# A change to a kernel

A Trainium2 kernel in Tile. Each change is traced through the code before it is run; then its result is given, and at the end why.

## The inputs

From the reference program:

~~~python
D_MODEL = 1024
BATCH = 1
SEQ = 1024
DEPTH = 2
N_EVEN = (DEPTH + 1) // 2
N_ODD = DEPTH // 2
A_WIDTH = D_MODEL // 2
A_EXPAND = 128
A_HEADS = A_WIDTH // A_EXPAND
A_DK = A_EXPAND
A_DV = A_WIDTH // A_HEADS
A_CHUNK = 64
B_WIDTH = D_MODEL - A_WIDTH
B_GROUPS = 4
B_GROUP_DIM = B_WIDTH // B_GROUPS
B_CHUNK = 128
C_HEADS = 16
C_HEAD_DIM = D_MODEL // C_HEADS
C_ROT_DIM = C_HEAD_DIM // 4
ROPE_THETA = 500000.0
C_BRANCHES = ((128, 1), (512, 4), (2048, 16))
C_BLOCK = 128
D_FF = 4 * D_MODEL
EPS = 1e-6
EVEN_IN = 4 * A_WIDTH + 2 * B_WIDTH
ODD_IN = 3 * D_MODEL
kernel_name = "hybrid_hgrn2_gmlp_dilated_attn"
F32 = jnp.float32
_drawn_inputs = setup_inputs
def setup_inputs(seed: int = 0) -> dict:
    key = jax.random.key(seed)
    ks = jax.random.split(key, 20)
    def nrm(k, shape, scale):
        return jax.random.normal(k, shape, F32) * scale
    def gain(k, shape):
        return 1.0 + 0.05 * jax.random.normal(k, shape, F32)
    return {
        'x': nrm(ks[0], (BATCH, SEQ, D_MODEL), 1.0),
        'positions': jnp.broadcast_to(jnp.arange(SEQ, dtype=jnp.int32), (BATCH, SEQ)),
        'norm_mix_pre': gain(ks[1], (DEPTH, D_MODEL)),
        'norm_mix_post': gain(ks[2], (DEPTH, D_MODEL)),
        'norm_ffn_pre': gain(ks[3], (DEPTH, D_MODEL)),
        'norm_ffn_post': gain(ks[4], (DEPTH, D_MODEL)),
        'w_in_even': nrm(ks[5], (N_EVEN, D_MODEL, EVEN_IN), D_MODEL ** -0.5),
        'lb_table': nrm(ks[6], (DEPTH + 1, A_WIDTH), 0.5),
        'a_norm': gain(ks[7], (N_EVEN, A_WIDTH)),
        'b_ln_g': gain(ks[8], (N_EVEN, B_WIDTH)),
        'b_ln_b': nrm(ks[9], (N_EVEN, B_WIDTH), 0.02),
        'b_ws': nrm(ks[10], (N_EVEN, B_GROUPS, B_CHUNK, B_CHUNK), B_CHUNK ** -0.5),
        'b_bias': 1.0 + nrm(ks[11], (N_EVEN, B_GROUPS, B_CHUNK), 0.1),
        'w_out_even': nrm(ks[12], (N_EVEN, A_WIDTH + B_WIDTH, D_MODEL), (A_WIDTH + B_WIDTH) ** -0.5),
        'w_in_odd': nrm(ks[13], (N_ODD, D_MODEL, ODD_IN), D_MODEL ** -0.5),
        'w_out_odd': nrm(ks[14], (N_ODD, D_MODEL, D_MODEL), D_MODEL ** -0.5),
        'w_ff1': nrm(ks[15], (DEPTH, D_MODEL, D_FF), D_MODEL ** -0.5),
        'w_ff2': nrm(ks[16], (DEPTH, D_FF, D_MODEL), D_FF ** -0.5),
    }
def setup_inputs(seed=0):
    import zlib
    import numpy as np
    out = dict(_drawn_inputs(seed))
    spreads = {}
    factors = {'lb_table': 3.307, 'a_norm': 2.676, 'b_ln_g': 3.73, 'b_ln_b': 8.0}
    for name, (base, spread) in spreads.items():
        noise = np.random.default_rng([zlib.crc32(name.encode()), seed]).standard_normal(out[name].shape)
        drawn = base * np.exp(spread * noise) if base else spread * noise
        out[name] = __import__('jax').numpy.asarray(drawn.astype(out[name].dtype))
    for name, factor in factors.items():
        out[name] = (out[name] * factor).astype(out[name].dtype)
    return out
~~~

## The kernel

This version passes the check below. Parts that the changes do not touch are left out, as marked.

~~~python
from contextlib import ExitStack
import concourse.bass as bass
import concourse.tile as tile
from concourse import mybir
F32 = mybir.dt.float32
F32R = mybir.dt.float32r
I32 = mybir.dt.int32
U8 = mybir.dt.uint8
AF = mybir.ActivationFunctionType
OP = mybir.AluOpType
PSUM = bass.MemoryType.PSUM
DRAM = bass.MemoryType.DRAM
P = 128
D = 1024
S = 1024
NT = S // P
NK = D // P
FF = 4096
EPS = 1e-6
WPN = 12288
ROPE_INV = [500000.0 ** (-j / 8.0) for j in range(8)]
LN2_8 = 8.0 * 0.6931471805599453
LN3_8 = 8.0 * 1.0986122886681098
GELU_C = 0.044715
GELU_S = 0.7978845608028654
NEG = -1.0e30
class Trunk:
    def __init__(self, ctx, tc, a, out):
        self.tc, self.nc, self.a, self.out = tc, tc.nc, a, out
        self.ctx = ctx
        nc = self.nc
        self.cp = ctx.enter_context(tc.tile_pool(name="const", bufs=1))
        self.rawp = ctx.enter_context(tc.tile_pool(name="raw", bufs=3))
        self.ps = ctx.enter_context(tc.tile_pool(name="ps", bufs=1, space=PSUM))
        self.dp = ctx.enter_context(tc.tile_pool(name="dram", bufs=1, space=DRAM))
        self.smp = ctx.enter_context(tc.tile_pool(name="small", bufs=6))
        self.HT = self.cp.tile([P, 2, NK, S], F32R, name="HT")
        self.WP = self.cp.tile([P, WPN], F32R, name="WP")
        self.wpos, self.wn, self.wlive = 0, 0, {}
        self.x1 = self.dp.tile([S, D], F32, name="x1")
        self.x2 = self.dp.tile([S, D], F32, name="x2")
        self.x3 = self.dp.tile([S, D], F32, name="x3")
        self.oTd = self.dp.tile([D, S], F32, name="oTd")
        self.late = []
    def after(self, n, fn):
        self.late.append([n, fn])
    def tick(self):
        run = []
        for e in self.late:
            e[0] -= 1
            if e[0] <= 0:
                run.append(e)
        for e in run:
            self.late.remove(e)
            e[1]()
    def flush(self):
        while self.late:
            self.tick()
    def mm_bank(self):
        return self.ps.tile([P, 512], F32, name="mm", tag="mm", bufs=3)
    def tr_bank(self, dt=F32):
        return self.ps.tile([P, 512], dt, name="tr", tag="tr", bufs=2)
    def a_bank(self):
        return self.ps.tile([P, 512], F32, name="pa", tag="pa", bufs=2)
    def b_bank(self):
        return self.ps.tile([P, 512], F32, name="pb", tag="pb", bufs=1)
    def small(self, n=1, dt=F32, nm="s"):
        return self.smp.tile([P, n], dt, name=f"{nm}{n}", tag=f"{nm}{n}")
    def walloc(self, n):
        al = 1536 if n % 1024 else 1024
        first = -(-self.wpos // al)
        for i in range(WPN // al):
            s = (first + i) * al % WPN
            e = s + n
            if not any(a < e and s < b for a, b in self.wlive.values()):
                break
        else:
            raise AssertionError("no room for weights")
        r = self.WP[:, s:e]
        self.wn += 1
        self.wlive[self.wn] = (s, e)
        self.wpos = e
        return r, self.wn
    def wfree(self, *ws):
        for w in ws:
            for key in w[1]:
                del self.wlive[key]
    def load_piece(self, hi, lo, srcs, n):
        nc = self.nc
        raw = self.rawp.tile([P, 512], F32, name="raw", tag="raw")[:, :n]
        m = n // len(srcs)
        for i, src in enumerate(srcs):
            nc.sync.dma_start(raw[:, i * m:(i + 1) * m], src)
        nc.scalar.activation(hi, raw, AF.Copy)
        nc.vector.tensor_tensor(lo, raw, hi.bitcast(F32), op=OP.subtract)
    def load_cols(self, w, segs, width, ks=range(0, NK, 2), buf=None):
        res = self.load_cols_lazy(w, segs, width, ks, buf)
        for _ in res[2]:
            pass
        return res
# ... lines 101 to 126 left out
    def load_rows(self, w, r0):
        res, keys = [], []
        for c in range(0, D, 512):
            b, key = self.walloc(1024)
            self.load_piece(b[:, :512], b[:, 512:], [w[r0:r0 + P, c:c + 512]], 512)
            res.append((b[:, :512], b[:, 512:]))
            keys.append(key)
        return res, keys
    def mm3(self, out, lh, ll, rh, rl, start, stop):
        nc = self.nc
        nc.tensor.matmul(out, lh, rh, start=start, stop=False)
        nc.tensor.matmul(out, lh, rl, start=False, stop=False)
        nc.tensor.matmul(out, ll, rh, start=False, stop=stop)
    def gemm_nat(self, t, w, c0, width, o=None):
        if o is None:
            o = self.mm_bank()[:, :width]
        ts = slice(t * P, (t + 1) * P)
        for k in range(NK):
            self.mm3(o, self.HT[:, 0, k, ts], self.HT[:, 1, k, ts],
                     w[0][k][0][:, c0:c0 + width], w[0][k][1][:, c0:c0 + width], k == 0, k == NK - 1)
        return o
    def gemm_tr(self, half, w, c0):
        bank = self.mm_bank()
        ts = slice(half * 512, half * 512 + 512)
        for k in range(NK):
            self.mm3(bank, w[0][k][0][:, c0:c0 + P], w[0][k][1][:, c0:c0 + P],
                     self.HT[:, 0, k, ts], self.HT[:, 1, k, ts], k == 0, k == NK - 1)
        return bank
    def rstd(self, ss, n, eps, dim):
        V = self.nc.vector
        t = self.small(n, nm="rt")
        V.tensor_scalar(t, ss, 1.0 / dim, eps, op0=OP.mult, op1=OP.add)
        i = self.small(n, I32, nm="ri")
        V.tensor_scalar(i, t.bitcast(I32), 1, None, op0=OP.logical_shift_right)
        y = self.small(n, I32, nm="rj")
        V.tensor_scalar(y, i, -1.0, float(0x5f3759df), op0=OP.mult, op1=OP.add)
        return self.newton(t, y.bitcast(F32), n, 3)
    def rstd_act(self, ss, n, eps, dim):
        t = self.small(n, nm="rt")
        self.nc.vector.tensor_scalar(t, ss, 1.0 / dim, eps, op0=OP.mult, op1=OP.add)
        y = self.small(n, nm="ry")
        self.nc.scalar.activation(y, t, AF.Abs_reciprocal_sqrt)
        return self.newton(t, y, n, 1)
    def newton(self, t, y, n, steps):
        V = self.nc.vector
        for _ in range(steps):
            z = self.small(n, nm="rz")
            if n == 1:
                V.tensor_scalar(z, t, y, y, op0=OP.mult, op1=OP.mult)
            else:
                V.tensor_tensor(z, y, y, op=OP.mult)
                V.tensor_tensor(z, z, t, op=OP.mult)
            V.tensor_scalar(z, z, -0.5, 1.5, op0=OP.mult, op1=OP.add)
            y2 = self.small(n, nm="rw")
            V.tensor_tensor(y2, y, z, op=OP.mult)
            y = y2
        return y
    def to_HT(self, t, parts):
        nc = self.nc
        ts = slice(t * P, (t + 1) * P)
        for b in range(2):
            tr = self.tr_bank()
            for j in range(4):
                nc.tensor.transpose(tr[:, j * P:(j + 1) * P], parts[4 * b + j], self.ident)
            tv = tr.rearrange("p (k t) -> p k t", k=4)
            hi = self.HT[:, 0, 4 * b:4 * b + 4, ts]
            nc.scalar.activation(hi, tv, AF.Copy)
            nc.vector.tensor_tensor(self.HT[:, 1, 4 * b:4 * b + 4, ts], tv, hi.bitcast(F32), op=OP.subtract)
    def prenorm(self, x, h, g):
        nc = self.nc
        ss = self.small(nm="ss")
        nc.scalar.activation(h, x, AF.Square, accum_out=ss)
        r = self.rstd_act(ss, 1, EPS, D)
        nc.vector.scalar_tensor_tensor(h, x, r, g, op0=OP.mult, op1=OP.mult)
    def h_to_HT(self, t, h):
        self.to_HT(t, [h[:, k * P:(k + 1) * P] for k in range(NK)])
    def row(self, pool, src, n, tag):
        r = pool.tile([P, n], F32, name=tag, tag=tag, bufs=1)
        self.nc.sync.dma_start(r, bass.AP(tensor=src.tensor, offset=src.offset, ap=[[0, P], [1, n]]))
        return r
    def consts(self):
        nc, cp = self.nc, self.cp
        self.ident = cp.tile([P, P], F32, name="ident")
        self.identr = cp.tile([P, P], F32R, name="identr")
        with ExitStack() as c:
            tp = c.enter_context(self.tc.tile_pool(name="tmpc", bufs=1, reuse_waits="tile"))
            d = tp.tile([P, P], I32, name="d")
            nc.gpsimd.iota(d, pattern=[[1, P]], base=0, channel_multiplier=-1)
            df = tp.tile([P, P], F32, name="df")
            nc.vector.tensor_copy(df, d)
            nc.vector.tensor_scalar(self.ident, df, 0.0, None, op0=OP.is_equal)
            nc.vector.tensor_scalar(self.identr, df, 0.0, None, op0=OP.is_equal)
    def rope_tables(self, tp):
        nc = self.nc
        pos = tp.tile([8, P], I32, name="pos")
        nc.sync.dma_start(pos, self.a["positions"].rearrange("o (t p) -> (o t) p", p=P))
        posf = tp.tile([8, P], F32, name="posf")
# ... lines 224 to 226 left out
        pc = tp.tile([P, 8], F32, name="pc")
        nc.vector.tensor_copy(pc, pt[:, :8])
        inv = tp.tile([P, 8], F32, name="inv")
        for j in range(8):
            nc.vector.memset(inv[:, j:j + 1], ROPE_INV[j])
        ang = tp.tile([P, 8, 8], F32, name="ang")
        nc.vector.tensor_tensor(ang, pc[:, :, None].to_broadcast([P, 8, 8]),
                                inv[:, None, :].to_broadcast([P, 8, 8]), op=OP.mult)
        n = tp.tile([P, 8, 8], F32, name="nrot")
# ... lines 236 to 242 left out
        ab = tp.tile([P, 8, 8], F32, name="ab")
# ... lines 244 to 246 left out
        self.cos2 = self.cp.tile([P, 8, 16], F32, name="cos2")
        self.sin2 = self.cp.tile([P, 8, 16], F32, name="sin2")
# ... lines 249 to 252 left out
    def consts0(self, pool):
        nc, a = self.nc, self.a
        with ExitStack() as c:
            tp = c.enter_context(self.tc.tile_pool(name="tmp0", bufs=1, reuse_waits="tile"))
            lt = tp.tile([12, P], F32, name="lt")
# ... lines 258 to 260 left out
            lb = tp.tile([P, 3, 4], F32, name="lb")
            nc.vector.tensor_copy(lb.rearrange("p d h -> p (d h)"), lp[:, :12])
            mx = tp.tile([P, 4], F32, name="lmx")
# ... lines 264 to 271 left out
            self.fc1 = pool.tile([P, 4], F32, name="fc1")
            self.fc0 = pool.tile([P, 4], F32, name="fc0")
            nc.vector.tensor_scalar(self.fc1, mx, -0.5, 0.5, op0=OP.mult, op1=OP.add)
            nc.vector.tensor_tensor(self.fc0, mx, self.fc1, op=OP.add)
            si = tp.tile([P, P], I32, name="si")
            ti = tp.tile([P, P], I32, name="ti")
            nc.gpsimd.iota(si, pattern=[[0, P]], base=0, channel_multiplier=1)
            nc.gpsimd.iota(ti, pattern=[[1, P]], base=0, channel_multiplier=0)
            xi = tp.tile([P, P], I32, name="xi")
            nc.vector.tensor_tensor(xi, si, ti, op=OP.bitwise_xor)
            xf = tp.tile([P, P], F32, name="xf")
            nc.vector.tensor_copy(xf, xi)
            gt = tp.tile([P, P], F32, name="gt")
            nc.vector.tensor_tensor(gt, ti, si, op=OP.is_gt)
            self.masks = pool.tile([P, 8, P], U8, name="masks")
            gs = []
            for l in range(7):
                g = tp.tile([P, P], F32, name=f"g{l}")
# ... lines 290 to 297 left out
            ge = tp.tile([P, P], F32, name="ge")
            nc.vector.tensor_tensor(ge, gt, self.ident, op=OP.add)
            nc.vector.tensor_scalar(ge, ge, 0.5, None, op0=OP.mult)
            self.wsT = pool.tile([P, 4, P], F32, name="wsT")
            ws = tp.tile([P, 4, P], F32, name="ws")
# ... lines 303 to 308 left out
            bs = tp.tile([4, P], F32, name="bs")
# ... lines 310 to 312 left out
            self.bsT = pool.tile([P, 4], F32, name="bsT")
# ... lines 314 to 318 left out
    def layer0_mix(self):
# ... lines 320 to 322 left out
        with ExitStack() as c:
            pl = c.enter_context(tc.tile_pool(name="l0", bufs=1, reuse_waits="tile"))
            oa = pl.tile([P, NT, 512], F32, name="oa")
            ob = pl.tile([P, NT, 512], F32, name="ob")
            plc = c.enter_context(tc.tile_pool(name="l0c", bufs=1, reuse_waits="tile"))
            with ExitStack() as c2:
                pn = c2.enter_context(tc.tile_pool(name="n0", bufs=2, reuse_waits="tile"))
                g = self.row(pn, a["norm_mix_pre"][0], D, "gpre")
                for t in range(NT):
                    x = pn.tile([P, D], F32, name="x")
                    nc.sync.dma_start(x, a["x"][0, t * P:(t + 1) * P, :])
                    h = pn.tile([P, D], F32, name="h")
# ... lines 335 to 339 left out
            with ExitStack() as c3:
                self.rope_tables(c3.enter_context(tc.tile_pool(name="tmpr", bufs=1, reuse_waits="tile")))
            pl2 = c.enter_context(tc.tile_pool(name="l0b", bufs=1, reuse_waits="tile"))
# ... lines 343 to 363 left out
            for n, (kind, c0) in enumerate(blocks):
# ... lines 365 to 371 left out
                for t in range(NT):
                    x = self.gemm_nat(t, cur, 0, 256)
                    if kind == "b":
                        if half == 0:
                            sums[t] = pl2.tile([P, 2], F32, name="bsum", tag="bsum", bufs=NT)
# ... lines 377 to 380 left out
                    elif kind == "u":
                        u = pl2.tile([P, 256], F32, name="u", tag="u", bufs=2)
                        self.gelu2(pl2, u, x)
                        nc.gpsimd.tensor_tensor(ob[:, t, cs], ob[:, t, cs], u, op=OP.mult)
                    else:
                        if half == 0:
                            self.onorm(pl2, oa[:, t])
                        th = pl2.tile([P, 256], F32, name="th", tag="th", bufs=2)
                        nc.scalar.activation(th, x, AF.Tanh, scale=0.5)
                        nc.vector.scalar_tensor_tensor(th, th, 1.0, x, op0=OP.add, op1=OP.mult)
                        nc.gpsimd.tensor_tensor(oa[:, t, cs], oa[:, t, cs], th, op=OP.mult)
                        if half == 1:
                            self.after(2, lambda t=t: self.to_HT(
                                t, [oa[:, t, k * P:(k + 1) * P] for k in range(4)] +
                                [ob[:, t, k * P:(k + 1) * P] for k in range(4)]))
# ... lines 396 to 398 left out
    def gelu2(self, pool, out, x, accum=None):
        nc = self.nc
        n = x.shape[-1]
        z = pool.tile([P, n], F32, name="gz", tag="gz", bufs=2)
        nc.scalar.activation(z, x, AF.Square)
        nc.vector.scalar_tensor_tensor(z, z, 1.0 / GELU_C, x, op0=OP.add, op1=OP.mult)
        nc.scalar.activation(z, z, AF.Tanh, scale=GELU_S * GELU_C)
        nc.vector.scalar_tensor_tensor(out, z, 1.0, x, op0=OP.add, op1=OP.mult, accum_out=accum)
    def gmlp_norm(self, pool, o, sums):
        nc = self.nc
        mu = self.small(nm="mu")
        nc.vector.tensor_tensor(mu, sums[:, 0:1], sums[:, 1:2], op=OP.add)
        nc.vector.tensor_scalar(mu, mu, -1.0 / 512, None, op0=OP.mult)
        vn = pool.tile([P, 512], F32, name="vn", tag="vn", bufs=3)
        ss = self.small(nm="ss")
        nc.scalar.activation(vn, o, AF.Square, bias=mu, accum_out=ss)
        r = self.rstd(ss, 1, 4.0 * EPS, 512)
        nc.vector.tensor_scalar(vn, o, mu, r, op0=OP.add, op1=OP.mult)
        nc.gpsimd.tensor_tensor(vn, vn, self.lng, op=OP.mult)
        nc.gpsimd.tensor_tensor(vn, vn, self.lnb, op=OP.add)
        return vn
    def gmlp_mix(self, o, vn):
        nc = self.nc
        tr = self.tr_bank()
        for g in range(4):
            nc.tensor.matmul(tr[:, g * P:(g + 1) * P], self.wsT[:, g], vn[:, g * P:(g + 1) * P],
                             start=True, stop=True)
        nc.vector.tensor_tensor(o.rearrange("p (g c) -> p g c", g=4), tr.rearrange("p (g c) -> p g c", g=4),
                                self.bsT[:, :, None].to_broadcast([P, 4, P]), op=OP.add)
    def onorm(self, pool, o):
        nc = self.nc
        ss = self.small(4, nm="ss")
        junk = pool.tile([P, 512], F32, name="vn", tag="vn", bufs=3)
        for h in range(4):
            nc.scalar.activation(junk[:, h * P:(h + 1) * P], o[:, h * P:(h + 1) * P], AF.Square,
                                 accum_out=ss[:, h:h + 1])
        r = self.rstd(ss, 4, EPS, P)
        ov = o.rearrange("p (h v) -> p h v", h=4)
        nc.vector.tensor_tensor(ov, ov, r[:, :, None].to_broadcast([P, 4, P]), op=OP.mult)
        nc.gpsimd.tensor_tensor(o, o, self.anr, op=OP.mult)
    def hgrn(self, pool, h, b, fps, qps, oa, state):
        nc = self.nc
        hs = slice(h * P, (h + 1) * P)
        F = pool.tile([P, 512], F32, name="hf", tag="hf", bufs=2)
        K = pool.tile([P, 512], F32, name="hk", tag="hk", bufs=2)
        Q = pool.tile([P, 512], F32, name="hq", tag="hq", bufs=2)
        A = pool.tile([P, 512], F32, name="hA", tag="hA", bufs=2)
        tot = pool.tile([P, 512], F32, name="htot", tag="htot", bufs=2)
        nc.gpsimd.memset(A, 0.0)
        nc.scalar.activation(F, fps, AF.Tanh, scale=0.5)
        nc.vector.tensor_scalar(F, F, self.fc1[:, h:h + 1], self.fc0[:, h:h + 1], op0=OP.mult, op1=OP.add)
        nc.vector.tensor_scalar(K, F, -1.0, 1.0, op0=OP.mult, op1=OP.add)
        nc.scalar.activation(Q, qps, AF.Tanh, scale=0.5)
        nc.vector.scalar_tensor_tensor(Q, Q, 1.0, qps, op0=OP.add, op1=OP.mult)
        def scores(level):
            pa = self.a_bank()
            for c in range(4):
                cs = slice(c * P, (c + 1) * P)
                nc.tensor.matmul(pa[:, cs], K[:, cs], Q[:, cs], start=True, stop=True)
            nc.vector.copy_predicated(A.rearrange("p (c t) -> p c t", c=4),
                                      self.masks[:, level][:, None, :].to_broadcast([P, 4, P]),
                                      pa.rearrange("p (c t) -> p c t", c=4))
# ... lines 461 to 476 left out
        tr = self.tr_bank()
# ... lines 478 to 480 left out
        Kn = pool.tile([P, 512], F32, name="hkn", tag="hkn", bufs=2)
        nc.scalar.activation(Kn, tr, AF.Copy)
        po = self.b_bank()
        for c in range(4):
# ... lines 485 to 489 left out
            if 4 * b + c < NT - 1:
                st = self.tr_bank()
                nc.tensor.matmul(st[:, :P], Kn[:, cs], v, start=True, stop=True)
                new = pool.tile([P, P], F32, name="hst", tag="hst", bufs=3)
# ... lines 494 to 500 left out
    def attn_mask(self, pool):
        G = self.nc.gpsimd
        self.maskd = self.dp.tile([P, S], F32, name="maskd")
        n = 256
        for c0 in range(0, S, n):
            x = pool.tile([P, D], F32, name="x", tag="x")
# ... lines 507 to 515 left out
            G.tensor_tensor(M, M, t, op=OP.add)
            G.tensor_scalar(M, M, -1.0, 0.0, op0=OP.add, op1=OP.max)
            self.nc.vector.tensor_scalar(e, d, 15, None, op0=OP.bitwise_and)
            G.tensor_scalar(t, e, 0, None, op0=OP.is_equal)
# ... lines 520 to 526 left out
            G.tensor_tensor(t, t, u, op=OP.add)
            G.dma_start(self.maskd[:, c0:c0 + n], t)
    def load_pair(self, w, p, ks=range(0, NK, 2)):
        return self.load_cols_lazy(w, [x * D + p * P for x in range(3)], P, ks)
    def layer1_mix(self):
        nc, a, tc = self.nc, self.a, self.tc
        with ExitStack() as c:
            pl = c.enter_context(tc.tile_pool(name="l1", bufs=2, reuse_waits="tile"))
            self.M = pl.tile([P, S], F32, name="amask", bufs=1)
            nc.sync.dma_start(self.M, self.maskd)
            self.QT, self.KT, self.VT = {}, {}, {}
            self.ready = -1
            gemm = self.qkv_stream(pl)
            busy = True
            for need in self.attn_stream(pl):
                while self.ready < need:
                    next(gemm)
                if busy:
                    busy = next(gemm, None) is not None
            assert not busy
    def qkv_stream(self, pl):
        w = self.a["w_in_odd"][0]
        wcur = self.wnext
        late = []
        for g in range(8 * NT):
            p, t = divmod(g, NT)
            if t == 0:
                self.KT[p] = pl.tile([P, 3, S], F32R, name="KT")
                self.VT[p] = pl.tile([P, NT, 2, P], F32R, name="VT")
                if p < 7:
                    wnext = self.load_pair(w, p + 1)
                else:
                    wnext = self.load_cols_lazy(self.a["w_out_odd"][0], [0], 256)
            o = self.mm_bank()[:, :384]
            ts = slice(t * P, (t + 1) * P)
            for k in range(NK):
                self.mm3(o, self.HT[:, 0, k, ts], self.HT[:, 1, k, ts], *wcur[0][k], k == 0, k == NK - 1)
                if k % 4 == 1:
                    next(wnext[2], None)
                if k == 4:
                    if late:
                        late.pop()()
                yield True
            late.append(self.qkv(pl, g, o))
            if t == NT - 1:
                self.wfree(wcur)
                wcur = wnext
        for _ in range(4):
            yield True
        late.pop()()
        self.wout = [wcur, self.load_cols(self.a["w_out_odd"][0], [256], 256)]
    def qkv(self, pl, g, o):
        nc = self.nc
        p, t = divmod(g, NT)
        VT, KT = self.VT[p], self.KT[p]
        nat = pl.tile([P, 4, 64], F32, name="nat")
        nc.scalar.activation(nat.rearrange("p a b -> p (a b)"), o[:, :256], AF.Copy)
        v = o[:, 256:384].rearrange("p (h d) -> p h d", h=2)
        nc.scalar.activation(VT[:, t, :, 0:64], v, AF.Copy)
        nc.vector.tensor_tensor(VT[:, t, :, 64:128], v, VT[:, t, :, 0:64].bitcast(F32), op=OP.subtract)
        ra = pl.tile([P, 4, 16], F32, name="ra")
        rb = pl.tile([P, 4, 16], F32, name="rb")
        G = nc.gpsimd
        G.tensor_tensor(ra, nat[:, :, 0:16], self.cos2[:, t][:, None, :].to_broadcast([P, 4, 16]), op=OP.mult)
        G.tensor_tensor(rb[:, :, 0:8], nat[:, :, 8:16], self.sin2[:, t, 0:8][:, None, :].to_broadcast([P, 4, 8]), op=OP.mult)
        G.tensor_tensor(rb[:, :, 8:16], nat[:, :, 0:8], self.sin2[:, t, 8:16][:, None, :].to_broadcast([P, 4, 8]), op=OP.mult)
        G.tensor_tensor(nat[:, :, 0:16], ra, rb, op=OP.add)
        SQ = pl.tile([P, 4, 64], F32R, name="SQ")
        SK = pl.tile([P, 2, 2, 64], F32R, name="SK")
        SL = pl.tile([P, 2, 64], F32R, name="SL")
        qn, kn = nat[:, 0:2], nat[:, 2:4]
        nc.scalar.activation(SQ[:, 0::3], qn, AF.Copy)
        nc.vector.tensor_tensor(SQ[:, 1:3], qn, SQ[:, 0::3].bitcast(F32), op=OP.subtract)
        nc.scalar.activation(SK[:, :, 0], kn, AF.Copy)
        nc.scalar.activation(SK[:, :, 1], kn, AF.Copy)
        nc.vector.tensor_tensor(SL, kn, SK[:, :, 0].bitcast(F32), op=OP.subtract)
        def turn():
            QT = pl.tile([P, 2, P], F32R, name="QT", bufs=4)
            tr = self.tr_bank(F32R)
            for x in range(2):
                nc.tensor.transpose(tr[:, x * P:(x + 1) * P], SQ[:, 2 * x:2 * x + 2].rearrange("p a b -> p (a b)"), self.identr)
            nc.scalar.activation(QT.rearrange("p a b -> p (a b)"), tr[:, :256], AF.Copy)
            tr = self.tr_bank(F32R)
            for x in range(2):
                nc.tensor.transpose(tr[:, x * P:(x + 1) * P], SK[:, x].rearrange("p a b -> p (a b)"), self.identr)
            nc.tensor.transpose(tr[:, 2 * P:3 * P], SL.rearrange("p a b -> p (a b)"), self.identr)
            nc.scalar.activation(KT[:, :, t * P:(t + 1) * P], tr[:, :384].rearrange("p (a b) -> p a b", a=3), AF.Copy)
            self.QT[g] = QT
            self.ready = g
        return turn
    def attn_stream(self, pl):
        units = [(p, m, x) for p in range(8) for m in range(4) for x in range(2)]
        prev = None
        for u in units + [None]:
            if u:
                p, m, x = u
                if x == 0:
                    oT = pl.tile([P, 256], F32, name="oT")
                ps = []
                for i in (2 * m, 2 * m + 1):
                    yield from self.scores(pl, p, i, x, ps)
            if prev:
                yield from self.values(pl, *prev)
            if u:
                prev = (p, m, x, ps, oT)
    def scores(self, pl, p, i, x, ps):
        nc = self.nc
        n = P * (i + 1)
        m0 = P * (NT - 1 - i)
        g = p * NT + i
        yield g
        Pt = pl.tile([P, S], F32, name="P", bufs=4)
        mx = self.small(2, nm="mx")
        half = slice(64 * x, 64 * x + 64)
        for c0 in range(0, n, 512):
            c1 = min(n, c0 + 512)
            if c0:
                yield g
            pa = self.a_bank()
            nc.tensor.matmul(pa[:, :c1 - c0], self.QT[g][:, x], self.KT[p][:, x, c0:c1], start=True, stop=False)
            nc.tensor.matmul(pa[:, :c1 - c0], self.QT[g][half, x], self.KT[p][half, 2, c0:c1], start=False, stop=True)
            nc.vector.tensor_tensor_reduce(out=Pt[:, c0:c1], in0=pa[:, :c1 - c0], in1=self.M[:, m0 + c0:m0 + c1],
                                           op0=OP.add, op1=OP.max, scale=1.0, scalar=-3.0e38,
                                           accum_out=mx[:, c0 // 512:c0 // 512 + 1])
        nm = self.small(nm="nm")
        if n > 512:
            nc.vector.tensor_tensor(nm, mx[:, 0:1], mx[:, 1:2], op=OP.max)
            nc.vector.tensor_scalar(nm, nm, -0.125, None, op0=OP.mult)
        else:
            nc.vector.tensor_scalar(nm, mx[:, 0:1], -0.125, None, op0=OP.mult)
        den = self.small(nm="den")
        nc.scalar.activation(Pt[:, :n], Pt[:, :n], AF.Exp, bias=nm, scale=0.125, accum_out=den)
        rd = self.small(nm="rd")
        nc.vector.reciprocal(rd, den)
        nc.vector.tensor_scalar(Pt[:, :n], Pt[:, :n], rd, None, op0=OP.mult)
        ps.append(Pt)
    def values(self, pl, p, m, x, Ps, oT):
        nc = self.nc
        VT = self.VT[p]
        po = self.b_bank()
        last = 2 * m + 1
        g = p * NT + last
        todo = None
        def product(PT, cols):
            for jj, c0, c1 in cols:
                out = po[:, 256 - (c1 - c0):256]
                for hl in range(2):
                    nc.tensor.matmul(out, VT[:, jj, x], PT[:, hl, c0:c1], start=(jj == 0 and hl == 0),
                                     stop=(jj == last and hl == 1), skip_group_check=True)
        for j in range(0, last + 1, 2):
            yield g
            tr = self.tr_bank()
            cols = []
            w = 0
            for jj in (j, j + 1):
                first = w
                for y, i in enumerate((2 * m, 2 * m + 1)):
                    if jj <= i:
                        nc.tensor.transpose(tr[:, w:w + P], Ps[y][:, jj * P:(jj + 1) * P], self.ident)
                        w += P
                cols.append((jj, first, w))
            PT = pl.tile([P, 2, 512], F32R, name="PT")
            nc.scalar.activation(PT[:, 0, :w], tr[:, :w], AF.Copy)
            nc.vector.tensor_tensor(PT[:, 1, :w], tr[:, :w], PT[:, 0, :w].bitcast(F32), op=OP.subtract)
            if todo:
                yield g
                product(*todo)
            todo = (PT, cols)
        yield g
        product(*todo)
        mine, other = slice(64 * x, 64 * x + 64), slice(64 - 64 * x, 128 - 64 * x)
        tmp = pl.tile([P, 256], F32, name="otmp")
        nc.scalar.activation(tmp[mine], po[other, :256], AF.Copy)
        nc.vector.tensor_tensor(oT[mine], po[mine, :256], tmp[mine], op=OP.add)
        if x:
            nc.gpsimd.dma_start(self.oTd[p * P:(p + 1) * P, m * 256:(m + 1) * 256], oT)
    def reload_oT(self, pool, t):
        nc = self.nc
        ts = slice(t * P, (t + 1) * P)
        raw = pool.tile([P, NK, P], F32, name="x", tag="x")
        nc.sync.dma_start(raw, self.oTd.rearrange("(k p) t -> p k t", p=P)[:, :, ts])
        hi = self.HT[:, 0, :, ts]
        nc.scalar.activation(hi, raw, AF.Copy)
        nc.vector.tensor_tensor(self.HT[:, 1, :, ts], raw, hi.bitcast(F32), op=OP.subtract)
    def out_and_ffn(self, l, wo, xin, xmid, xout):
        nc, a, tc = self.nc, self.a, self.tc
        w1, w2 = a["w_ff1"][l], a["w_ff2"][l]
        with ExitStack() as c:
            pl = c.enter_context(tc.tile_pool(name=f"f{l}", bufs=2, reuse_waits="tile"))
            gpost = self.row(pl, a["norm_mix_post"][l], D, "gpost")
            gpre = self.row(pl, a["norm_ffn_pre"][l], D, "gpre")
            ys = [pl.tile([P, D], F32, name=f"y{t}", tag=f"y{t}", bufs=1) for t in range(NT)]
            if l == 1:
                for t in range(NT):
                    self.reload_oT(pl, t)
            wide = pl.tile([P, 4 * NK * 256], F32R, name="wide", tag="hid", bufs=1)
# ... lines 723 to 736 left out
            hid = pl.tile([P, 8 * S], F32R, name="hid", tag="hid", bufs=1).rearrange("p (h j t) -> p h j t", h=2, j=4)
# ... lines 738 to 741 left out
            for g in range(ng):
# ... lines 743 to 765 left out
                for t in range(NT):
# ... lines 767 to 777 left out
                    if g == ng - 1:
                        self.tick()
                        x = self.postnorm(pl, t, ys[t], gpost, xmid, xout)
                        if l == 0:
                            self.prenorm(x, ys[t], gpre)
                            self.after(3, lambda t=t: self.h_to_HT(t, ys[t]))
                self.wfree(*r2)
            if l == 0:
# ... lines 786 to 789 left out
    def ff1(self, pl, hid, j, hf, w, c0):
        nc = self.nc
        bank = self.gemm_tr(hf, w, c0)
        ts = slice(hf * 512, hf * 512 + 512)
        r = pl.tile([P, 512], F32, name="relu")
        nc.scalar.activation(r, bank, AF.Relu)
        nc.scalar.activation(hid[:, 0, j, ts], r, AF.Square)
        nc.vector.tensor_tensor(r, r, r, op=OP.mult)
        nc.vector.tensor_tensor(hid[:, 1, j, ts], r, hid[:, 0, j, ts].bitcast(F32), op=OP.subtract)
    def postnorm(self, pl, t, y, g, xin, xout):
        nc = self.nc
        rows = slice(t * P, (t + 1) * P)
        x = pl.tile([P, D], F32, name="x", tag="x")
        nc.sync.dma_start(x, xin[rows, :])
        ss = self.small(2, nm="ps")
        junk = pl.tile([P, 512], F32, name="relu")
        for hf in range(2):
            nc.scalar.activation(junk, y[:, hf * 512:hf * 512 + 512], AF.Square, accum_out=ss[:, hf:hf + 1])
        s1 = self.small(nm="s1")
        nc.vector.tensor_tensor(s1, ss[:, 0:1], ss[:, 1:2], op=OP.add)
        r = self.rstd_act(s1, 1, EPS, D)
        nc.vector.scalar_tensor_tensor(y, y, r, g, op0=OP.mult, op1=OP.mult)
        nc.gpsimd.tensor_tensor(x, x, y, op=OP.add)
        nc.gpsimd.dma_start(xout[rows, :], x)
        return x
    def build(self):
        a = self.a
        self.consts()
        self.layer0_mix()
        self.out_and_ffn(0, a["w_out_even"][0], a["x"][0], self.x1, self.x2)
        self.layer1_mix()
        self.out_and_ffn(1, a["w_out_odd"][0], self.x2, self.x3, self.out[0])
_INS = ["x", "positions", "norm_mix_pre", "norm_mix_post", "norm_ffn_pre", "norm_ffn_post", "w_in_even", "lb_table",
        "a_norm", "b_ln_g", "b_ln_b", "b_ws", "b_bias", "w_out_even", "w_in_odd", "w_out_odd", "w_ff1", "w_ff2"]
_OUTS = [((1, 1024, 1024), "float32")]
def trunk_kernel(tc, args, out):
    with ExitStack() as ctx:
        Trunk(ctx, tc, args, out).build()
def kernel(**inputs):
    import numpy as _np
# ... lines 830 to 835 left out
    for name in _INS:
        v = _np.ascontiguousarray(inputs[name])
        arrays[f"in_{name}_dram"] = v
        args[name] = nc.dram_tensor(f"in_{name}_dram", v.shape, _mybir.dt.from_np(v.dtype), kind="ExternalInput").ap()
    outs = []
    for i, (shape, dtype) in enumerate(_OUTS):
        dt = _mybir.dt.from_np(_np.dtype(dtype))
        outs.append(nc.dram_tensor(f"out_{i}_dram", shape, dt, kind="ExternalOutput").ap())
# ... lines 844 to 848 left out
~~~

## The check

Each version is built for the chip and then run in the instruction-level simulator with its race detector on. The run must end, and the outputs must be finite and agree with the reference within bounds. A version can fail by a data race, a semaphore race, a deadlock, NaN or inf, wrong values, a read of memory that it has not written, or a refusal by the build. The simulator fills memory that was never written with NaN and refuses most reads of bytes that still belong to an earlier tile. Tile gives a tile its slot at its first write; tiles of one tag take their slots in the order in which the code first writes them, while other ready work may be reordered; a deadlock over slots is found when the kernel is built. The race detector takes semaphore waits and drains, with what follows from them, as order. Queue order serves between TensorE's matmuls and transposes, except in the row-tile case below; on another engine it does not order a compute instruction's write after an earlier compute instruction's read, whatever the distance. It also counts as data races, when nothing orders them, two engines on one PSUM bank and 32-partition quadrant, reads included; two matmuls from different row tiles of one tiling mode into one bank and quadrant; and two Pool instructions in which different Q7 cores both read or both write the same 16 partitions, the cores being counted from each operand's start partition. A wait on an engine's compute instruction covers its earlier compute instructions. Most reads of SBUF or PSUM bytes last written under another tensor's name are refused, padding included.

## Change 1, to the kernel above

~~~diff
--- before.py
+++ after.py
@@ -536,14 +536,42 @@
             nc.sync.dma_start(self.M, self.maskd)
             self.QT, self.KT, self.VT = {}, {}, {}
             self.ready = -1
-            gemm = self.qkv_stream(pl)
-            busy = True
-            for need in self.attn_stream(pl):
-                while self.ready < need:
-                    next(gemm)
-                if busy:
-                    busy = next(gemm, None) is not None
-            assert not busy
+            c.enter_context(tc.manual_schedule())
+            self.gemm = self.qkv_stream(pl)
+            units = [(p, m, x) for p in range(8) for m in range(4) for x in range(2)]
+            Ps, oT = [], None
+            for f in self.scores(pl, *units[0], Ps):
+                f()
+            for n, (p, m, x) in enumerate(units):
+                if x == 0:
+                    oT = pl.tile([P, 256], F32, name="oT")
+                T, V = self.values(pl, p, m, x, Ps, oT)
+                Ps = []
+                Sc = self.scores(pl, *units[n + 1], Ps) if n + 1 < len(units) else []
+                h = (len(Sc) + 1) // 2
+                T[0]()
+                self.chunk()
+                for y in range(m + 1):
+                    if y < m:
+                        T[y + 1]()
+                        self.chunk()
+                    if m == 0:
+                        self.steps(Sc)
+                    self.chunk()
+                    V[y]()
+                    if m and y < 2:
+                        self.steps(Sc[:h] if y == 0 else Sc[h:])
+                self.chunk()
+                self.chunk()
+            while self.chunk():
+                pass
+    def chunk(self):
+        return next(self.gemm, False)
+    def steps(self, fs):
+        for i, f in enumerate(fs):
+            f()
+            if i % 2:
+                self.chunk()
     def qkv_stream(self, pl):
         w = self.a["w_in_odd"][0]
         wcur = self.wnext
@@ -614,67 +642,48 @@
             self.QT[g] = QT
             self.ready = g
         return turn
-    def attn_stream(self, pl):
-        units = [(p, m, x) for p in range(8) for m in range(4) for x in range(2)]
-        prev = None
-        for u in units + [None]:
-            if u:
-                p, m, x = u
-                if x == 0:
-                    oT = pl.tile([P, 256], F32, name="oT")
-                ps = []
-                for i in (2 * m, 2 * m + 1):
-                    yield from self.scores(pl, p, i, x, ps)
-            if prev:
-                yield from self.values(pl, *prev)
-            if u:
-                prev = (p, m, x, ps, oT)
-    def scores(self, pl, p, i, x, ps):
-        nc = self.nc
-        n = P * (i + 1)
-        m0 = P * (NT - 1 - i)
-        g = p * NT + i
-        yield g
-        Pt = pl.tile([P, S], F32, name="P", bufs=4)
-        mx = self.small(2, nm="mx")
+    def scores(self, pl, p, m, x, Ps):
+        nc = self.nc
         half = slice(64 * x, 64 * x + 64)
-        for c0 in range(0, n, 512):
+        state = {}
+        def step(i, c0):
+            n = P * (i + 1)
+            m0 = P * (NT - 1 - i)
+            g = p * NT + i
+            while self.ready < g:
+                self.chunk()
+            if c0 == 0:
+                state["P"] = pl.tile([P, S], F32, name="P", bufs=4)
+                state["mx"] = self.small(2, nm="mx")
+            Pt, mx = state["P"], state["mx"]
             c1 = min(n, c0 + 512)
-            if c0:
-                yield g
             pa = self.a_bank()
             nc.tensor.matmul(pa[:, :c1 - c0], self.QT[g][:, x], self.KT[p][:, x, c0:c1], start=True, stop=False)
             nc.tensor.matmul(pa[:, :c1 - c0], self.QT[g][half, x], self.KT[p][half, 2, c0:c1], start=False, stop=True)
             nc.vector.tensor_tensor_reduce(out=Pt[:, c0:c1], in0=pa[:, :c1 - c0], in1=self.M[:, m0 + c0:m0 + c1],
                                            op0=OP.add, op1=OP.max, scale=1.0, scalar=-3.0e38,
                                            accum_out=mx[:, c0 // 512:c0 // 512 + 1])
-        nm = self.small(nm="nm")
-        if n > 512:
-            nc.vector.tensor_tensor(nm, mx[:, 0:1], mx[:, 1:2], op=OP.max)
-            nc.vector.tensor_scalar(nm, nm, -0.125, None, op0=OP.mult)
-        else:
-            nc.vector.tensor_scalar(nm, mx[:, 0:1], -0.125, None, op0=OP.mult)
-        den = self.small(nm="den")
-        nc.scalar.activation(Pt[:, :n], Pt[:, :n], AF.Exp, bias=nm, scale=0.125, accum_out=den)
-        rd = self.small(nm="rd")
-        nc.vector.reciprocal(rd, den)
-        nc.vector.tensor_scalar(Pt[:, :n], Pt[:, :n], rd, None, op0=OP.mult)
-        ps.append(Pt)
+            if c1 < n:
+                return
+            nm = self.small(nm="nm")
+            if n > 512:
+                nc.vector.tensor_tensor(nm, mx[:, 0:1], mx[:, 1:2], op=OP.max)
+                nc.vector.tensor_scalar(nm, nm, -0.125, None, op0=OP.mult)
+            else:
+                nc.vector.tensor_scalar(nm, mx[:, 0:1], -0.125, None, op0=OP.mult)
+            den = self.small(nm="den")
+            nc.scalar.activation(Pt[:, :n], Pt[:, :n], AF.Exp, bias=nm, scale=0.125, accum_out=den)
+            rd = self.small(nm="rd")
+            nc.vector.reciprocal(rd, den)
+            nc.vector.tensor_scalar(Pt[:, :n], Pt[:, :n], rd, None, op0=OP.mult)
+            Ps.append(Pt)
+        return [lambda i=i, c0=c0: step(i, c0) for i in (2 * m, 2 * m + 1) for c0 in range(0, P * (i + 1), 512)]
     def values(self, pl, p, m, x, Ps, oT):
         nc = self.nc
         VT = self.VT[p]
-        po = self.b_bank()
         last = 2 * m + 1
-        g = p * NT + last
-        todo = None
-        def product(PT, cols):
-            for jj, c0, c1 in cols:
-                out = po[:, 256 - (c1 - c0):256]
-                for hl in range(2):
-                    nc.tensor.matmul(out, VT[:, jj, x], PT[:, hl, c0:c1], start=(jj == 0 and hl == 0),
-                                     stop=(jj == last and hl == 1), skip_group_check=True)
-        for j in range(0, last + 1, 2):
-            yield g
+        state = {}
+        def turn(j):
             tr = self.tr_bank()
             cols = []
             w = 0
@@ -688,18 +697,27 @@
             PT = pl.tile([P, 2, 512], F32R, name="PT")
             nc.scalar.activation(PT[:, 0, :w], tr[:, :w], AF.Copy)
             nc.vector.tensor_tensor(PT[:, 1, :w], tr[:, :w], PT[:, 0, :w].bitcast(F32), op=OP.subtract)
-            if todo:
-                yield g
-                product(*todo)
-            todo = (PT, cols)
-        yield g
-        product(*todo)
-        mine, other = slice(64 * x, 64 * x + 64), slice(64 - 64 * x, 128 - 64 * x)
-        tmp = pl.tile([P, 256], F32, name="otmp")
-        nc.scalar.activation(tmp[mine], po[other, :256], AF.Copy)
-        nc.vector.tensor_tensor(oT[mine], po[mine, :256], tmp[mine], op=OP.add)
-        if x:
-            nc.gpsimd.dma_start(self.oTd[p * P:(p + 1) * P, m * 256:(m + 1) * 256], oT)
+            state[j] = PT, cols
+        def product(j):
+            if j == 0:
+                state["po"] = self.b_bank()
+            po = state["po"]
+            PT, cols = state[j]
+            for jj, c0, c1 in cols:
+                out = po[:, 256 - (c1 - c0):256]
+                for hl in range(2):
+                    nc.tensor.matmul(out, VT[:, jj, x], PT[:, hl, c0:c1], start=(jj == 0 and hl == 0),
+                                     stop=(jj == last and hl == 1), skip_group_check=True)
+            if j + 1 < last:
+                return
+            mine, other = slice(64 * x, 64 * x + 64), slice(64 - 64 * x, 128 - 64 * x)
+            tmp = pl.tile([P, 256], F32, name="otmp")
+            nc.scalar.activation(tmp[mine], po[other, :256], AF.Copy)
+            nc.vector.tensor_tensor(oT[mine], po[mine, :256], tmp[mine], op=OP.add)
+            if x:
+                nc.gpsimd.dma_start(self.oTd[p * P:(p + 1) * P, m * 256:(m + 1) * 256], oT)
+        js = range(0, last + 1, 2)
+        return [lambda j=j: turn(j) for j in js], [lambda j=j: product(j) for j in js]
     def reload_oT(self, pool, t):
         nc = self.nc
         ts = slice(t * P, (t + 1) * P)
~~~

### Trace

1. Hunks in order.
 - `layer1_mix`: the consumer loop over `attn_stream` becomes a hand-paced loop inside `tc.manual_schedule()`. New names are `self.gemm`, `chunk()` and `steps()`. Among the tags whose order moves are `P` (4 slots), `PT` (2), `oT` (2), `QT` (4), `KT`/`VT` (2), PSUM `tr` (2), `pa` (2), `pb` (1) and `mm` (3).
 - `attn_stream` is removed.
 - `scores` becomes a list of closures, one per `(i, c0)`, each with `while self.ready < g: self.chunk()`.
 - `values` becomes two lists, `turn(j)` and `product(j)`. `po` is now taken in `product(0)`.
 - `qkv_stream` and `qkv` are unchanged; only the calls that drive them move.

2. Indices. `js = range(0, last + 1, 2)` with `last = 2m+1` has m+1 entries, so `T[y + 1]` for y < m and `V[y]` for y <= m are in range. The last product is j = 2m: `j + 1 < last` is 2m+1 < 2m+1, false, so the epilogue runs there. For m = 0 it runs at j = 0. `Sc` holds 2 closures for m = 0 and m = 1 (n = 128, 256 and 384, 512) and 4 for m = 2, 3. With m >= 1, y takes 0 and 1, so both halves of `Sc` run. Every score is produced once.

3. Closures. `Ps = []` is rebound after `values(...)` has taken the old list, and `scores` fills the new one, so `turn` reads the right pair. `state["P"]` is replaced at `c0 == 0` and appended on `c1 == n`, before the next i starts. Defaults `i=i, c0=c0, j=j` bind correctly. The values match the old ones.

4. Does `P` with 4 slots suffice in code order? During unit n, its two tiles are live and unit n+1 writes two. Unit n-1's last `turn` is already issued. Four slots serve.

5. `PT`, 2 slots: T[0], T[1], V[0], T[2], V[1] and so on. At T[y+1] the tiles y and y+1 are live and y-1 was read by V[y-1]. It fits. `pb`: `po` is first written in V[0], read in the last V, and the next unit's comes later. `tr` and `pa` tiles are read right after being written. `oT` is written in the x = 0 epilogue and stored in the x = 1 one; it fits.

6. `mm`, `nat`, `SQ`, `SK`, `SL`: `late.pop()()` for g-1 runs at k == 4 of g, before `qkv(g)`. At most two sets are live.

7. `QT` has 4 slots (`bufs=4`), and its producer is paced by `chunk()`. Can the producer get more than four tiles ahead of the last reader? Number the `next(self.gemm)` calls N. Call 8g+k+1 performs step k of block g. `turn` of block G runs at k == 4 of block G+1, so QT[G] is written at call 8G+13. QT[8p+i] is last read in the scores of unit (p, i//2, 1), and these closures run while unit (p, i//2, 0) is in `T`/`V`. So call 8(G+4)+13 must come after that read.

8. Calls per unit, without forcing. The loop gives 1 + m + (m+1) + 2 = 2m+4, and `steps` adds one per odd index of each list.
 - (0,0): 4+1 = 5. (0,1): 4+1 = 5.
 - (1,0): 6+0 = 6, because the halves have one closure each.
 - (1,1): 6+2 = 8, the next unit having 4 closures.
 - (2,0): 8+2 = 10. (2,1): 8+2 = 10.
 - (3,0): 10+2 = 12.
 - (3,1): 10+0 = 10, the next unit (p+1, 0, 0) having 2 closures in halves of one.
 The sum is 66 per head pair, while the producer needs 8·8 = 64. The stream gains two calls on its readers per pair.

9. First pair by hand. The opening scores force N = 13 (ready 0), then 21 (ready 1). Unit (0,0) ends at 26. Unit (0,1): 27, forced to 29 for i = 2 and to 37 for i = 3, then 38, 39, 41. Unit (1,0) ends at 47. Unit (1,1): 48, 49, 50, two closures, 51, 52, forced to 53 for i = 5, 54, 56. Unit (2,0) ends at 66, (2,1) at 76, (3,0) at 88, (3,1) at 98. Limits are met: QT[0] is read for x = 1 at N = 22, below 45; QT[4] at 59, below 77; QT[6] at 79, below 93.

10. Later pairs, with N relative to 64p. Pair 1 starts at 98 - 64 = 34. No `while` forces anything: i = 3 needs 37 and N is already 40, i = 5 needs 53 and N is 55, i = 7 needs 69 and N is past it. So each pair adds exactly 2: starts are 34, 36, 38, 40, 42, 44, 46 for p = 1 to 7. In a middle pair, p = 3: start 38, `T[0]()`, call 39, then the closure for (3,0,1), i = 0, reads QT[24], while QT[28] is written at relative 45. That closes for p = 3. For p = 5: start 42, call 43, read, still below 45.

11. p = 6: start 44. Unit (6,0,0) runs `T[0]()` and then `self.chunk()`, which is relative call 45, absolute 429 = 8·53+5. That is k = 4 of block 53, so `late.pop()()` runs `turn` of block 52 and writes QT[52]. The four slots hold QT[48], QT[49], QT[50] and QT[51]. QT[48] still has a read to come: `self.QT[g][:, x]` with x = 1 in the scores of (6,0,1), issued by `self.steps(Sc)` after this call. QT[49] to QT[51] also have later reads. No slot can be free at the first write of QT[52].

12. Did the old loop have the same exposure? There, code order was not the final order: the scheduler could hold the QT write and let the ready score matmuls go first. Within `tc.manual_schedule()` the code's order is the issue order, as its name says. The write of QT[52] then wants a release that only later-coded instructions give. The Trainium skill does not say how this mode resolves it; the slot is assigned at the first write, so with none released, allocation cannot go on.

13. Remaining places. `KT`/`VT`, 2 slots: KT[p+2] is first written at relative call 141 of pair p, long after the readers of KT[p] are done (the pair ends at about 112 even for the largest start). The tail `while self.chunk()` ends on False when the generator returns, which is after `self.wout` is set. PSUM bank use and the operands are unchanged, `skip_group_check` included, so no new operand rule arises.

14. Weighing. Values, indices and the other tags close. The one fault is the `QT` ring: 66 calls against 64 per pair carries the producer, at the start of pair 6, one call past what four slots allow. It is fixed by counts, so it would be met on every build that keeps code order, before anything runs. The forecast is a slot deadlock on `QT`. The remaining doubt is whether the manual mode may still move that write.

Verdict before the run: it deadlocks (chance of passing: 13 in 100).

### Result

The version deadlocked.

~~~text
DeadlockException: Deadlock detected!
Tile raw_17994 (needed by I-17995, InstDMACopy from kernel.py::93) is waiting for a slot of tag 'raw' (without tag= or offset=, a tile's tag is its name) of pool 'raw' (bufs=3); all of that tag's slots are held by raw_17982, raw_17986, raw_17990.
Tile QT_17627 (needed by I-17631, InstActivation from kernel.py::636) is waiting for a slot of tag 'QT' (without tag= or offset=, a tile's tag is its name) of pool 'l1' (bufs=4); all of that tag's slots are held by QT_17169, QT_17294, QT_17403, QT_17504.
Tile tr_17641 (needed by I-17642, InstMatmult from kernel.py::694) is waiting for a slot of tag 'tr' (without tag= or offset=, a tile's tag is its name) of pool 'ps' (bufs=2); all of that tag's slots are held by tr_17628, tr_17632.
If the tiles on a line above must be live at the same time, raise bufs= for their tag or give some of them another tag.
  line 862, in kernel: with _tile.TileContext(nc) as tc:
~~~

## Trying a fix

Step 14 names the 66-to-64 drift. The QT line has QT_17627 waiting at I-17631 while QT_17169, QT_17294, QT_17403 and QT_17504 hold all four slots. In the tr line, tr_17628 and tr_17632 block tr_17641, which places the stop likely at pair 7. Pacing must shed two calls per pair.

~~~diff
--- before.py
+++ after.py
@@ -563,5 +563,6 @@
                         self.steps(Sc[:h] if y == 0 else Sc[h:])
                 self.chunk()
-                self.chunk()
+                if m < 3:
+                    self.chunk()
             while self.chunk():
                 pass
~~~

Units (3,0) and (3,1) now make 11 and 9 calls, so a pair makes 64. Every pair from 1 on starts at relative call 32, and QT[8p+4] is written at 45, well after the last reads of QT[8p], near 34. Relative calls 53, 61, 69, 77, 85 and 93 also follow their readers. No space is added. The tail after pair 7, with its weight loads in code order, is the main doubt. Chance of passing: 84 in 100.

The patched version passed the check.

The run confirms that 64 calls per pair avoid the deadlock; the patched version was not run on a chip. The patch cures the fault for the check and gives up one interleaved call each in (3,0) and (3,1). "Pacing must shed two calls per pair" is too strong: by count, one would start pair 7 at relative 39. "The tail after pair 7" is false: call 517 now falls inside unit (7,2,1).

## Why change 1 failed

QT[G] is written at call 8G+13, so QT[60] comes at 493. Pair 6 starts after 428 and spends 66, so 493 and 494 are its last two `self.chunk()` calls. The ids after that write leave room for what follows there, likely three `mm3` matmuls and `oT` of unit (7,0,0), before `T[0]()`.

QT[56] to QT[59] hold the slots, so ScalarE waits, and both `tr` tiles need that copy or a later one. TensorE stops at `T[0]()`, which is coded before the scores of (7,0,1), the last readers of QT[56]. This closes the ring.

The rule is inferred from the message and the ids: under `tc.manual_schedule()` each engine keeps code order, while engines advance separately and wait for slots. The first kernel, also `bufs=4`, let the scheduler move ready work.

On a chip. The build stops while the instructions are being ordered, so no program exists and nothing reaches a chip.

The trace in hindsight. The forecast was right, and step 8's 66 against 64 decides it; the place is wrong. Step 11, "No slot can be free at the first write of QT[52]", is false. Call 429 follows `T[0]()` of (6,0,0), and the next score matmuls need only `pa`, so TensorE reads QT[48] and frees it while ScalarE waits. Step 12, "allocation cannot go on", fails likewise. Step 7's "must come after that read" is too strong for the same reason. Step 14, "at the start of pair 6", should likely be QT[60], call 493, the end of (6,3,1). Its "the other tags close" misses that `tr` (2 slots) completes the ring. Step 12 left open how the manual mode treats slots; the result shows that it does not let the later score matmuls pass the waiting `T[0]()`.

To carry over. When a kernel goes over to `tc.manual_schedule()`, count for each ring how far its writer runs ahead of its last reader. Where the write is coded before that read, follow each engine's own order, to see whether the read waits behind the stalled write, on the same engine or through a second ring that the stalled engine holds, as `tr` here.
